# A change to a kernel

A Trainium2 kernel in Tile. Each change is traced through the code before it is run; then its result is given, and at the end why.

## The inputs

From the reference program:

~~~python
D_MODEL = 1024
BATCH = 1
SEQ = 512
DEPTH = 2
DEC_BATCH = 8
DEC_SEQ = 4
PAST_LEN = 2048
PAGE_SIZE = 128
N_MIXERS = 2
N_DELTA_LAYERS = (DEPTH + 1) // 2
N_SWA_LAYERS = DEPTH // 2
DN_QK_HEADS = 8
DN_V_HEADS = 16
DN_V_PER_QK = DN_V_HEADS // DN_QK_HEADS
DN_HEAD_K = 128
DN_HEAD_V = 128
DN_KEY_DIM = DN_QK_HEADS * DN_HEAD_K
DN_VAL_DIM = DN_V_HEADS * DN_HEAD_V
DN_CONV_DIM = 2 * DN_KEY_DIM + DN_VAL_DIM
DN_CONV = 4
DN_CHUNK = 64
DN_IN_DIM = DN_CONV_DIM + DN_VAL_DIM + 2 * DN_V_HEADS
SWA_HEADS = 16
SWA_KV_HEADS = 4
SWA_GROUPS = SWA_HEADS // SWA_KV_HEADS
SWA_HEAD_DIM = 64
SWA_QKV_DIM = (SWA_HEADS + 2 * SWA_KV_HEADS) * SWA_HEAD_DIM
SWA_SCALE = SWA_HEAD_DIM ** -0.5
WINDOW = 128
D_FF = -(-8 * D_MODEL // (3 * 256)) * 256
RMS_EPS = 1e-6
L2_EPS = 1e-6
kernel_name = "hybrid_gdn_swa_sink_alibi_step"
_drawn_inputs = setup_inputs
def setup_inputs(seed: int = 0) -> dict:
    key = jax.random.key(seed)
    ks = jax.random.split(key, 26)
    f32 = jnp.float32
    nrm = lambda k, shape, scale: jax.random.normal(k, shape, f32) * scale
    NA, NB = N_DELTA_LAYERS, N_SWA_LAYERS
    cache_rows = min(WINDOW, PAST_LEN)
    dt = jnp.exp(jax.random.uniform(ks[13], (NA, DN_V_HEADS), f32, math.log(1e-3), math.log(1e-1)))
    return {
        "x_prompt": nrm(ks[0], (BATCH, SEQ, D_MODEL), 1.0),
        "x_sample": nrm(ks[1], (DEC_BATCH, DEC_SEQ, D_MODEL), 1.0),
        "state_conv": nrm(ks[2], (NA, DEC_BATCH, DN_CONV - 1, DN_CONV_DIM), 1.0),
        "state_delta": nrm(ks[3], (NA, DEC_BATCH, DN_V_HEADS, DN_HEAD_K, DN_HEAD_V), 0.5),
        "cache_k": nrm(ks[4], (NB, DEC_BATCH, cache_rows, SWA_KV_HEADS, SWA_HEAD_DIM), 1.0),
        "cache_v": nrm(ks[5], (NB, DEC_BATCH, cache_rows, SWA_KV_HEADS, SWA_HEAD_DIM), 1.0),
        "norm_mix": 1.0 + nrm(ks[6], (DEPTH, D_MODEL), 0.05),
        "norm_ffn": 1.0 + nrm(ks[7], (DEPTH, D_MODEL), 0.05),
        "norm_final": 1.0 + nrm(ks[8], (D_MODEL,), 0.05),
        "dn_w_in": nrm(ks[9], (NA, D_MODEL, DN_IN_DIM), D_MODEL ** -0.5),
        "dn_conv_w": nrm(ks[10], (NA, DN_CONV, DN_CONV_DIM), DN_CONV ** -0.5),
        "dn_a_log": jnp.log(jax.random.uniform(ks[11], (NA, DN_V_HEADS), f32, 1.0, 16.0)),
        "dn_dt_bias": dt + jnp.log(-jnp.expm1(-dt)),
        "dn_norm_w": 1.0 + nrm(ks[12], (NA, DN_HEAD_V), 0.05),
        "dn_w_out": nrm(ks[14], (NA, DN_VAL_DIM, D_MODEL), DN_VAL_DIM ** -0.5),
        "swa_w_qkv": nrm(ks[15], (NB, D_MODEL, SWA_QKV_DIM), D_MODEL ** -0.5),
        "swa_b_qkv": nrm(ks[16], (NB, SWA_QKV_DIM), 0.02),
        "swa_sinks": nrm(ks[17], (NB, SWA_HEADS), 1.0),
        "swa_w_o": nrm(ks[18], (NB, SWA_HEADS * SWA_HEAD_DIM, D_MODEL), (SWA_HEADS * SWA_HEAD_DIM) ** -0.5),
        "swa_b_o": nrm(ks[19], (NB, D_MODEL), 0.02),
        "ffn_w_gu": nrm(ks[20], (DEPTH, D_MODEL, 2 * D_FF), D_MODEL ** -0.5),
        "ffn_w_down": nrm(ks[21], (DEPTH, D_FF, D_MODEL), D_FF ** -0.5),
    }
def setup_inputs(seed=0):
    import zlib
    import numpy as np
    out = dict(_drawn_inputs(seed))
    spreads = {}
    factors = {'swa_b_qkv': 2.82, 'swa_sinks': 3.278, 'swa_b_o': 3.445}
    for name, (base, spread) in spreads.items():
        noise = np.random.default_rng([zlib.crc32(name.encode()), seed]).standard_normal(out[name].shape)
        drawn = base * np.exp(spread * noise) if base else spread * noise
        out[name] = __import__('jax').numpy.asarray(drawn.astype(out[name].dtype))
    for name, factor in factors.items():
        out[name] = (out[name] * factor).astype(out[name].dtype)
    return out
~~~

## The kernel

This version passes the check below. Parts that the changes do not touch are left out, as marked.

~~~python
from contextlib import ExitStack
import numpy as np
import concourse.bass as bass
import concourse.tile as tile
from concourse import mybir
from concourse._compat import with_exitstack
F32 = mybir.dt.float32
F32R = mybir.dt.float32r
BF16 = mybir.dt.bfloat16
AF = mybir.ActivationFunctionType
ALU = mybir.AluOpType
P = 128
SEQ = 512
NB = 8
NT = 4
TOK = SEQ + NB * NT
CUT = 256
HALVES = ((0, CUT), (CUT, TOK))
DM = 1024
KD = DM // P
DFF = 2816
KF = DFF // P
NCH = SEQ // P
CONVW = 3 + SEQ + NB * (3 + NT)
YW = CONVW - 3
YS = 3 + SEQ
EPS = 1e-6
PREB = 2
KQB = 3
ACC, PT = 2, 2
QB = 6
WRAW, WHI = 3, 3
PLAN = ("ba kq0 rn gt t0 p0 v0 s0 m0 kq1 v1 c0 t1 p1 z0 kq2 o0 s1 m1 v2 p2 "
        "c1 t2 z1 o1 kq3 s2 m2 v3 t3 c2 z2 p3 z3 o2 s3 m3 c3 wa wb o3")
PLAN_A = "kv q0 q3 a0 q1 a1 q2 a3 q5 q4 a2 s0 q6 q7 a7 s1 a6 a4 a5 w0 w1"
NEG = -1.0e30
def _layout(fields):
    out, off = {}, 0
    for name, n in fields:
        out[name] = (off, n)
        off += n
    return out, off
PAR, PAR_N = _layout([
# ... lines 44 to 46 left out
KON, KON_N = _layout([
    ("ident", 128), ("delta", 8), ("selba", 32), ("selS", 32), ("selJ", 2), ("partk", 1), ("partu", 1), ("slopes", 4),
])
KG, KG_N = _layout([
    ("maskp", 256), ("masks", 256), ("utri", 128), ("utris", 128), ("onesb", 128), ("sel", 5),
])
KA, KA_N = _layout([("rel", 256), ("rels", 160)])
def hw(f):
    return HALVES[f][1] - HALVES[f][0]
def hc(f):
    return slice(*HALVES[f])
SLOPES = [float(np.float32(2.0 ** (-8.0 * (i + 1) / 16))) for i in range(16)]
# ... lines 59 to 65 left out
):
    nc = tc.nc
    PS = bass.MemoryType.PSUM
    PE, DVE, ACT, POOL = nc.tensor, nc.vector, nc.scalar, nc.gpsimd
    cpool = ctx.enter_context(tc.tile_pool(name="cpool", bufs=1))
    wpool = ctx.enter_context(tc.tile_pool(name="wpool", bufs=2))
    hpool = ctx.enter_context(tc.tile_pool(name="hpool", bufs=1))
    tpool = ctx.enter_context(tc.tile_pool(name="tpool", bufs=2))
    pools = {}
    def psum_pools(stack, **bufs):
        for tag, n in bufs.items():
            pools[tag] = stack.enter_context(tc.tile_pool(name=f"ps_{tag}", bufs=n, space=PS))
    dpool = ctx.enter_context(tc.tile_pool(name="dpool", bufs=2, space=bass.MemoryType.DRAM))
    def bank(tag, name):
        return pools[tag].tile([P, 512], F32, tag=tag, name=name)
    def tmp(tag, name):
        return tpool.tile([P, CONVW + 5], F32, tag=tag, name=name, bufs=3 if tag == "y" else PREB)
    par = cpool.tile([P, PAR_N], F32, name="par")
    kon = cpool.tile([P, KON_N], F32, name="kon")
    ones = cpool.tile([P, P], F32, name="ones")
    DVE.memset(ones, 1.0)
    mhalf = cpool.tile([P, 17], F32, name="mhalf")
    DVE.memset(mhalf, -0.5)
    ACT.activation(cpool.tile([P, 1], F32, name="warm"), ones[:, 0:1], AF.Exp)
    nc.sync.dma_start(par, par_d)
    def pc(name, i=0, n=1):
        o = PAR[name][0]
        return par[:, o + i:o + i + n]
    def kc(name):
        o, w = KON[name]
        return kon[:, o:o + w]
    ident = kc("ident")
    def load_w(src, n, name):
        raw = wpool.tile([P, 512], F32, tag="wraw", name=f"wr_{name}", bufs=WRAW)
        nc.sync.dma_start(raw[:, :n], src)
        return raw
    def split_w(raw, o, n, name):
        hi = wpool.tile([P, 512], F32R, tag="whi", name=f"wh_{name}", bufs=WHI)
        ACT.copy(hi[:, :n], raw[:, o:o + n])
        lo = wpool.tile([P, 512], F32R, tag="wlo", name=f"wl_{name}", bufs=WHI)
        DVE.tensor_tensor(lo[:, :n], raw[:, o:o + n], hi[:, :n], ALU.subtract)
        return hi, lo
    fillers = []
# ... lines 109 to 118 left out
        def run(f, k0, nj, hi, lo, only=None):
            for j in range(nj) if only is None else (only,):
                xh, xl = rhs(k0 + j)
                if fillers and j % 2 == 0:
                    fillers.pop(0)()
                sl = slice(j * m, (j + 1) * m)
                for wi, (wt, xt) in enumerate(((hi, xh), (hi, xl), (lo, xh))):
                    PE.matmul(
                        ps[f][:m, :hw(f)], lhsT=wt[:, sl], rhs=xt[:, hc(f)],
                        start=(k0 + j == 0 and wi == 0), stop=(k0 + j == total - 1 and wi == 2),
                    )
        def split(p):
            if early is not None:
                return early.pop(0)
            k0, nj, raw, o, nm = p
            return (k0, nj, *split_w(raw, o, nj * m, nm))
# ... lines 135 to 146 left out
    def halves(ps, *aps):
        for f in range(2):
            yield (ps[f][:, :hw(f)], *(ap[:, hc(f)] for ap in aps))
    h_hi, h_lo = {}, {}
    st = {}
    def norm_sq(idx, kt, xt):
        if kt == 0:
            st["ss"] = (tmp("y", "ss0")[:, :TOK] if idx == 0 else ss1) if idx < 2 else npool.tile([P, TOK], F32, tag="ss", name=f"ss{idx}")
            ACT.activation(st["ss"], xt, AF.Square)
        else:
            sq = tmp("pre", f"sq{idx}_{kt}")
            ACT.activation(sq[:, :TOK], xt, AF.Square)
            DVE.tensor_tensor(st["ss"], st["ss"], sq[:, :TOK], ALU.add)
    def norm_split(idx, kt, xt):
        hi = hpool.tile([P, TOK], F32R, tag=f"hh{kt}", name=f"hh{idx}_{kt}")
        lo = hpool.tile([P, TOK], F32R, tag=f"hl{kt}", name=f"hl{idx}_{kt}")
        nw = pc("norm", idx * 8 + kt)
        ACT.activation(hi, xt, AF.Identity, scale=nw)
        DVE.scalar_tensor_tensor(lo, xt, nw, hi, ALU.mult, ALU.subtract)
        h_hi[kt], h_lo[kt] = hi, lo
    def norm_feed(idx, kt, xt):
        norm_split(idx, kt, xt)
        norm_sq(idx, kt, xt)
    def rsqrt_col(out, v, n):
        POOL.tensor_tensor(out, v, mhalf[:, :n], ALU.pow)
    def rstd_rows(sums, idx, pool, ctag, rtag, dg, r=None, fs=(0, 1)):
# ... lines 173 to 180 left out
        v = pool.tile([P, n], F32, tag="nv", name=f"nv{idx}_{fs[0]}")
        DVE.tensor_scalar(v, pcol[:, 0:n], 1.0 / DM, EPS, ALU.mult, ALU.add)
        y = pool.tile([P, n], F32, tag="ny", name=f"ny{idx}_{fs[0]}")
# ... lines 184 to 196 left out
    def norm_rstd(idx, ctag="pt", rtag="sc"):
        dg = npool.tile([P, 6, P], F32, tag="ndg", name=f"ndg{idx}")
        r = npool.tile([P, TOK], F32, tag="rstd", name=f"rstd{idx}")
        return rstd_rows([st["ss"]], idx, npool, ctag, rtag, dg, r)
    def hrhs(k):
        return h_hi[k], h_lo[k]
    ogsc = dpool.tile([KD, P, TOK], F32, tag="ogsc", name="ogsc", bufs=1)
    nc.scalar.dma_start(kon, kon_d)
    with ExitStack() as gctx:
        psum_pools(gctx, acc=3, t=2, c=2, v=1)
        with tc.tile_pool(name="x0", bufs=1) as npool:
# ... lines 208 to 210 left out
            for kt in range(KD):
                xt = npool.tile([P, TOK], F32, name=f"x0_{kt}")
# ... lines 213 to 217 left out
        def renorm(tiles, rstd0):
            for kt, hn in enumerate(tiles):
                (nc.sync if kt % 2 else nc.scalar).dma_start(hn, xT[:, kt, :])
                (DVE if kt % 2 else POOL).tensor_tensor(hn, hn, rstd0, ALU.mult)
            for kt, hn in enumerate(tiles):
                hi = hpool.tile([P, TOK], F32R, tag=f"hh{kt}", name=f"hh0n_{kt}")
                lo = hpool.tile([P, TOK], F32R, tag=f"hl{kt}", name=f"hl0n_{kt}")
                ACT.mul(hi, hn, pc("norm", kt))
                DVE.scalar_tensor_tensor(lo, hn, pc("norm", kt), hi, ALU.mult, ALU.subtract)
                h_hi[kt], h_lo[kt] = hi, lo
        xsc = [dpool.tile([KD, P, TOK], F32, tag=f"xsc{i}", name=f"xsc{i}", bufs=1) for i in range(3)]
        def w_out_pass(i, ops):
            k0, n = ((0, 8), (8, 4), (12, 4))[i]
            for m in range(KD):
                xt = tmp("y", f"xr{i}_{m}")[:, :TOK]
                nc.sync.dma_start(xt, xsc[i - 1][m] if i else xT[:, m, :])
                ps = dense(w_out[m][:, k0 * P:(k0 + n) * P], f"wo{i}_{m}", lambda k: ops[k], [n])
                for p, xi in halves(ps, xt):
                    DVE.tensor_tensor(xi, p, xi, ALU.add)
                nc.sync.dma_start(xsc[i][m], xt)
                if i == 2:
                    norm_feed(1, m, xt)
        def w_out_first():
            ops = []
            for kt in range(KD):
                og = tmp("y", f"ogl{kt}")[:, :TOK]
                nc.sync.dma_start(og, ogsc[kt])
                hi = hpool.tile([P, TOK], F32R, tag=f"hh{kt}", name=f"oh{kt}")
                lo = hpool.tile([P, TOK], F32R, tag=f"hl{kt}", name=f"ol{kt}")
                ACT.copy(hi, og)
                DVE.tensor_tensor(lo, og, hi, ALU.subtract)
                ops.append((hi, lo))
            w_out_pass(0, ops)
        ops, ss1 = gdn(gctx, tc, locals())
        w_out_pass(2, ops)
    npool = ctx.enter_context(tc.tile_pool(name="npool", bufs=1))
    xpool = ctx.enter_context(tc.tile_pool(name="xpool", bufs=1))
    x = [xpool.tile([P, TOK], F32, name=f"x{kt}") for kt in range(KD)]
    def ffn(layer, nidx):
        with ExitStack() as fctx:
            psum_pools(fctx, sc=2, pt=1, acc=5)
            apool = fctx.enter_context(tc.tile_pool(name=f"apool{layer}", bufs=1))
# ... lines 260 to 264 left out
            for i in range(KF):
# ... lines 266 to 276 left out
                hi = apool.tile([P, TOK], F32R, name=f"ah{layer}_{i}")
                lo = apool.tile([P, TOK], F32R, name=f"al{layer}_{i}")
# ... lines 279 to 292 left out
    def finish(src, ah, al):
        m = KD - 1
        wh, wl = [], []
        for i, k in enumerate(range(0, KF, 4)):
            n = min(4, KF - k) * P
            raw = load_w(src[:, k * P:k * P + n], n, f"wdl{i}")
            wh.append(hpool.tile([P, TOK], F32R, tag=f"hh{i}", name=f"wdlh{i}"))
            wl.append(hpool.tile([P, TOK], F32R, tag=f"hl{i}", name=f"wdll{i}"))
# ... lines 301 to 303 left out
        for f in range(2):
# ... lines 305 to 310 left out
            with tc.high_priority():
# ... lines 312 to 314 left out
                dg = npool.tile([P, 6, P], F32, tag="ndg", name=f"ndg4_{f}")
# ... lines 316 to 332 left out
def gdn(ctx, tc, env):
    nc, PE, DVE, ACT, POOL = (env[k] for k in ("nc", "PE", "DVE", "ACT", "POOL"))
    tmp, bank, dense, halves = (env[k] for k in ("tmp", "bank", "dense", "halves"))
    pc, kc, ident, ones, hrhs, rsqrt_col = (env[k] for k in ("pc", "kc", "ident", "ones", "hrhs", "rsqrt_col"))
    fillers = env["fillers"]
    dpool, ogsc = env["dpool"], env["ogsc"]
    w_in, w_ba, sconv, sdelta = env["w_in"], env["w_ba"], env["sconv"], env["sdelta"]
    cs_out, sp_out, ss_out, kg_d = env["cs_out"], env["sp_out"], env["ss_out"], env["kg_d"]
    c1 = ctx.enter_context(tc.tile_pool(name="g1", bufs=1))
    maskp = c1.tile([P, 256], BF16, name="maskp")
    masks = c1.tile([P, 256], BF16, name="masks")
    sel = c1.tile([68, 5], F32R, name="sel")
    identr = c1.tile([P, P], BF16, name="identr")
    dnw = c1.tile([P, 1], F32, name="dnw")
    DVE.tensor_scalar(dnw, pc("dnw"), 0.5, None, ALU.mult)
    delta = kc("delta")
    N = 68
    col = {}
    def newcol(name, n=N):
        col[name] = c1.tile([P, n], F32, name=f"c_{name}")
        return col[name]
    p2 = ctx.enter_context(tc.tile_pool(name="g2", bufs=2))
    def big(tag, name, bufs, dt=F32, rows=P):
        return p2.tile([rows, 1024], dt, tag=tag, name=name, bufs=bufs)
    rstd0 = env["rstd_rows"](
        [env["st"]["ss"]], 0, p2, "v", "t", big("sub", "ndg0", 3).rearrange("p (a b) -> p a b", b=P)[:, :6],
        p2.tile([P, TOK], F32, tag="z", name="rstd0", bufs=4))
    def proj_ba():
        ps = dense(w_ba, "wba", hrhs, [8], m=32, kouter=True, early=env["w_ba0"])
        baT = p2.tile([P, TOK], F32, tag="z", name="baT", bufs=4)[:32]
        for p, o in halves(ps, baT):
            ACT.copy(o, p[:32])
        return baT
    def gates(baT):
        kg = p2.tile([P, 16, P], F32, tag="BA", name="kg", bufs=4).rearrange("p a b -> p (a b)")
        nc.scalar.dma_start(kg[:, :KG_N], kg_d)
        def kgc(name):
            o, w = KG[name]
            return kg[:, o:o + w]
        packs = []
        def small(n):
            if not packs or packs[-1][1] + n > 512:
                t = p2.tile([P, 4, P], F32, tag="Vb", name=f"gk{len(packs)}", bufs=6)
                packs.append([t.rearrange("p a b -> p (a b)"), 0])
            t, o = packs[-1]
            packs[-1][1] = o + n
            return t[:, o:o + n]
        ACT.copy(maskp, kgc("maskp"))
# ... lines 381 to 393 left out
        X = small(2 * N)
# ... lines 395 to 411 left out
        s2 = small(2 * N)
# ... lines 413 to 438 left out
        G = newcol("G")
        DVE.tensor_copy(G, gp[:, 0:N])
        GL = small(N)
# ... lines 442 to 449 left out
        DVE.tensor_scalar(newcol("bh"), beta, 0.5, None, ALU.mult)
    def conv_silu(m, slot, cso, scst, emit, r=None):
        ps = dense(w_in[m], f"win{m}", hrhs, [8])
        pre = tmp("pre", f"pre{m}")
# ... lines 454 to 471 left out
        def srows(t):
            return t[:, YS:CONVW].rearrange("p (b t) -> p b t", t=3 + NT)[:, :, :NT]
        return emit(th, y, srows(th), srows(y))
    def sil(out, th, y):
        DVE.scalar_tensor_tensor(out, th, 1.0, y, ALU.add, ALU.mult)
    def hv(t):
        return t.rearrange("p (h c) -> p h c", h=4)
    class Grp:
        pass
    def open_group(g):
        q = Grp()
        q.g = g
        q.cso = p2.tile([P, 8, 27], F32, tag="cso", name=f"cso{g}", bufs=1)
        q.scst = p2.tile([P, 8, 24], F32, tag="scst", name=f"scst{g}", bufs=1)
        nc.sync.dma_start(q.scst, sconv[:, 8 * g:8 * g + 8])
        return q
    def proj_kq(q):
        g = q.g
        kq = p2.tile([P, 2, NCH, 2, P], F32, tag="KQ", name=f"KQ{g}", bufs=KQB)
        q.KQ = [kq[:, 0], kq[:, 1]]
        q.O = kq
        q.KQS = p2.tile([P, 2, P], F32, tag="KQS", name=f"KQS{g}")
        kqsv = q.KQS.rearrange("p c (h b t) -> p c h b t", h=4, t=NT)
        for kind in range(2):
            for j in range(2):
                def emit(th, y, ths, ys, j=j, kind=kind):
                    sil(q.KQ[j][:, :, kind, :], th[:, :SEQ].rearrange("p (n c) -> p n c", n=NCH),
                        y[:, :SEQ].rearrange("p (n c) -> p n c", n=NCH))
                    for i in range(2):
                        sil(kqsv[:, kind, 2 * j + i], ths, ys)
                conv_silu((8 if kind == 0 else 0) + 2 * g + j, 2 * kind + j, q.cso, q.scst, emit,
                          rstd0 if g == 0 else None)
    def tphase(q):
        g, KQ, KQS = q.g, q.KQ, q.KQS
        ssk = p2.tile([P, 9], F32, tag="ssk", name=f"ssk{g}")
        ssq = q.ssq = p2.tile([P, 9], F32, tag="ssq", name=f"ssq{g}", bufs=3)
        q.Kt = big("Kt", f"Kt{g}", 2).rearrange("p (j n c) -> p j n c", j=2, n=NCH)
        for j in range(2):
            for kind in range(2):
# ... lines 511 to 513 left out
                for n in range(NCH):
                    junk = p2.tile([P, P], BF16, tag="junk", bufs=1, name=f"jk{g}_{j}_{kind}_{n}")
# ... lines 516 to 520 left out
        q.KtS = p2.tile([P, P], F32, tag="KtS", name=f"KtS{g}", bufs=1)
        for kind in range(2):
            PE.transpose(pt[:, kind * P:(kind + 1) * P], KQS[:, kind, :], ident)
        for kind in range(2):
            junk = p2.tile([P, P], BF16, tag="junk", bufs=1, name=f"jks{g}_{kind}")
# ... lines 526 to 530 left out
        rk = p2.tile([P, 9], F32, tag="rk", name=f"rk{g}")
        rsqrt_col(rk, ssk, 9)
        lk = p2.tile([P, 9], F32, tag="lk", name=f"lk{g}")
        ACT.activation(lk, ssk, AF.Ln)
        def pcol(name):
            return col[name][:, 0:64].rearrange("p (n h) -> p n h", h=16)[:, :, 4 * g:4 * g + 4]
        def bc(t, j):
            return t[:, 4 * j:4 * j + 4].unsqueeze(2).to_broadcast([P, NCH, 2])
        cbk = q.cbk = p2.tile([P, 17], F32, tag="cbk", name=f"cbk{g}")
        ckd = q.ckd = p2.tile([P, 17], F32, tag="ckd", name=f"ckd{g}")
        R = p2.tile([P, 34], F32, tag="R", name=f"R{g}")
# ... lines 542 to 548 left out
        Rh = p2.tile([P, 34], F32R, tag="Rh", name=f"Rh{g}")
        DVE.tensor_copy(Rh, R)
        RR = p2.tile([P, 68], F32, tag="RR", name=f"RR{g}")
        RRv = RR[:, 0:64].rearrange("p (n l r) -> p n l r", n=NCH, l=2)
        def v8(t):
            return t[:, 0:32].rearrange("p (n r) -> p n r", n=NCH)
# ... lines 555 to 571 left out
        D1 = dpool.tile([4, NCH, 4, 32, 32], F32, tag="D1", name=f"D1_{g}")
        for hf in range(2):
            ba = p2.tile([P, 2, 4, 2, P], F32, tag="BA", name=f"BA{g}_{hf}", bufs=4)
            q.BA.append(ba)
            for n2 in range(2):
# ... lines 577 to 581 left out
                for j in range(2):
# ... lines 583 to 587 left out
                    for i in range(2):
                        h = 2 * j + i
                        e = p2.tile([P, 256], F32, tag="E", name=f"E{g}_{n}_{h}", bufs=2)
# ... lines 591 to 595 left out
            for b in range(4):
                bs = slice(32 * b, 32 * b + 32)
                nc.sync.dma_start(
                    D1[b, 2 * hf:2 * hf + 2].rearrange("n h s c -> s (n h) c"),
                    ba[bs, :, :, 0, bs].rearrange("p n h c -> p (n h) c"),
                )
        pes = bank("t", f"pes{g}")
        PE.matmul(pes[:, 0:256], lhsT=sel[:, 4:5].to_broadcast([68, P]), rhs=bd[:, 0:2].rearrange("p a b -> p (a b)"),
                  start=True, stop=False)
        PE.matmul(pes[:, 0:256], lhsT=identr, rhs=masks, start=False, stop=True)
        PE.matmul(pes[:, 256:512], lhsT=KQS[:, 0, :], rhs=KQS.rearrange("p a b -> p (a b)"), start=True, stop=True)
        es = p2.tile([P, 256], F32, tag="E", name=f"Es{g}", bufs=2)
        ACT.activation(es, pes[:, 0:256], AF.Exp, bias=col["nG"][:, 64 + g:65 + g])
        BAs = q.BAs = p2.tile([P, 2, P], F32, tag="BAs", name=f"BAs{g}")
        DVE.scalar_tensor_tensor(BAs.rearrange("p a b -> p (a b)"), pes[:, 256:512], rk[:, 8:9], es, ALU.mult, ALU.mult)
        Lb = big("sub", f"Lb{g}", 3)
        nc.sync.dma_start(Lb, D1.rearrange("b n h s c -> (b n h) (s c)").unsqueeze(0).to_broadcast([2, 64, 1024]))
        Lb = Lb.rearrange("p (s c) -> p s c", s=32)
        TU = big("sub", f"Tn{g}", 3)
        Tn = TU[:, :512].rearrange("p (s c) -> p s c", s=32)
# ... lines 616 to 618 left out
        for j in range(31):
            r_, w = 31 - j, j // 2 + 1
            tt = p2.tile([P, 136], F32, tag="subt", name=f"subt{g}_{j}", bufs=1)
            tv = tt[:, :r_ * w].rearrange("p (a b) -> p a b", b=w)
            POOL.tensor_tensor(tv, Lb[:, j, j + 1:32].unsqueeze(2).to_broadcast([P, r_, w]),
                              Tn[:, j, 0:w].unsqueeze(1).to_broadcast([P, r_, w]), ALU.mult)
            POOL.tensor_tensor(Tn[:, j + 1:32, 0:w], Tn[:, j + 1:32, 0:w], tv, ALU.subtract)
        Tt = Lb.rearrange("p s c -> p (s c)")[:, :512].rearrange("p (c s) -> p c s", s=32)
        DVE.tensor_copy(Tt, Tn.rearrange("p a b -> p b a"))
        D2 = dpool.tile([2, 4, NCH, 4, 32, 32], F32, tag="D2", name=f"D2_{g}")
# ... lines 629 to 632 left out
        TU = TU.rearrange("p (u c) -> p u c", c=64)
# ... lines 634 to 644 left out
        MT = p2.tile([P, P], F32, tag="s128", name=f"MT{g}", bufs=3)
# ... lines 646 to 648 left out
        Mn = p2.tile([P, P], F32, tag="s128", name=f"Mn{g}", bufs=3)
# ... lines 650 to 652 left out
        M1 = p2.tile([P, P], F32, tag="s128", name=f"M1{g}", bufs=3)
# ... lines 654 to 656 left out
        q.TTs = p2.tile([P, P], F32, tag="TTs", name=f"TTs{g}")
# ... lines 658 to 660 left out
    def merge(q):
        g, TU = q.g, q.TU
        for hf in range(2):
            ba = q.BA[hf]
            us = [(n2, h, 8 * hf + 4 * n2 + h) for n2 in range(2) for h in range(4)]
            def plain(t):
                return t.rearrange("p (b k c) -> p b c k", k=2, c=16)
            W1 = p2.tile([P, 8, 32], F32, tag="E", name=f"W1{g}_{hf}", bufs=2)
# ... lines 669 to 681 left out
            def v8c(t):
                return t.rearrange("p (n h c) -> p n h c", n=2, h=4)
            ACT.copy(ba[0:32, :, :, 0, 32:64], v8c(py[0:32, 0:256]))
            ACT.copy(TU[32:64, 8 * hf:8 * hf + 8, 0:32].rearrange("p u (k c) -> p u c k", k=2),
                     py[32:64, 0:256].rearrange("p (u c k) -> p u c k", u=8, k=2))
            ACT.copy(ba[64:96, :, :, 0, 96:128], v8c(py[64:96, 0:256]))
            pw2 = bank("v", f"pw2{g}_{hf}")
            for i, (n2, h, u_) in enumerate(us):
                c = slice(i * 64, i * 64 + 64)
                PE.matmul(pw2[64:128, c], lhsT=ba[0:64, n2, h, 0, 64:128], rhs=plain(TU[0:64, u_, :]), start=True, stop=True)
            W2 = p2.tile([P, 8, 64], F32, tag="un", name=f"W2{g}_{hf}", bufs=1)
            ACT.mul(W2[64:128].rearrange("p h c -> p (h c)"), pw2[64:128, 0:512], -1.0)
            py2 = bank("v", f"py2{g}_{hf}")
            for i, (n2, h, u_) in enumerate(us):
                c = slice(i * 64, i * 64 + 64)
                PE.matmul(py2[0:64, c], lhsT=W2[64:128, i, :], rhs=ba[64:128, n2, h, 0, 64:128], start=True, stop=True)
            ACT.copy(ba[0:64, :, :, 0, 64:128], v8c(py2[0:64, 0:512]))
    def proj_v(q):
        g = q.g
        q.Vb = [p2.tile([P, 4, P], F32, tag="Vb", name=f"Vb{g}_{n}", bufs=6) for n in range(NCH)]
        q.VS = p2.tile([P, 4, NB, NT], F32, tag="VS", name=f"VS{g}")
        for h in range(4):
            def emit(th, y, ths, ys):
                sil(q.VS[:, h], ths, ys)
                sil(y[:, :SEQ], th[:, :SEQ], y[:, :SEQ])
                return y
            VT = conv_silu(16 + 4 * g + h, 4 + h, q.cso, q.scst, emit)
            pv = bank("v", f"pv{g}_{h}")
            for n in range(NCH):
                PE.transpose(pv[:, n * P:(n + 1) * P], VT[:, n * P:(n + 1) * P], ident)
            for n in range(NCH):
                cc = n * 16 + 4 * g + h
                ACT.mul(q.Vb[n][:, h, :], pv[:, n * P:(n + 1) * P], col["bh"][:, cc:cc + 1])
        nc.gpsimd.dma_start(cs_out[:, 8 * g:8 * g + 8], q.cso)
    def chain(q):
        g, KQ = q.g, q.KQ
        S = p2.tile([P, 4, P], F32, tag="S", name=f"S{g}", bufs=1)
        def outputs(n, un):
            Of = q.O[:, :, n].rearrange("p j i c -> p j (i c)")
            po = bank("c", f"po{g}_{n}")
            for h in range(4):
                PE.matmul(po[:, h * P:(h + 1) * P], lhsT=q.BA[n // 2][:, n % 2, h, 1, :], rhs=un[:, h], start=True, stop=True)
            pov = po.rearrange("p (j c) -> p j c", j=2)
            if n > 0:
                DVE.tensor_tensor(Of, pov, Of, ALU.add)
            else:
                ACT.copy(Of, pov)
        for n in range(NCH):
            V = q.Vb[n]
            Kd = p2.tile([P, 4, P], F32, tag="Kd", name=f"Kd{g}_{n}", bufs=1)
# ... lines 732 to 751 left out
            un = p2.tile([P, 4, P], F32, tag="un", name=f"un{g}_{n}", bufs=1)
            ACT.copy(un.rearrange("p a b -> p (a b)"), pu)
            pS = bank("c", f"pS{g}_{n}")
            for h in range(4):
                PE.matmul(pS[:, h * P:(h + 1) * P], lhsT=Kd[:, h, :], rhs=un[:, h], start=True, stop=True)
            if n > 0:
                for h in range(4):
                    cc = n * 16 + 4 * g + h
                    DVE.scalar_tensor_tensor(S[:, h], S[:, h], col["eGl"][:, cc:cc + 1], pS[:, h * P:(h + 1) * P],
                                             ALU.mult, ALU.add)
            else:
                DVE.tensor_copy(S.rearrange("p a b -> p (a b)"), pS)
            outputs(n, un)
        nc.gpsimd.dma_start(sp_out[4 * g:4 * g + 4].rearrange("h k v -> k h v"), S)
    def states(q):
        g, KQS = q.g, q.KQS
        Sg = q.Sg = [p2.tile([P, 16, P], F32, tag="Sg", name=f"Sg{g}_{i}", bufs=2) for i in range(2)]
        for i in range(2):
            nc.sync.dma_start(Sg[i], sdelta[g, :, 16 * i:16 * i + 16])
        kqp = p2.tile([P, 3, 2, P], BF16, tag="kqp", name=f"kqp{g}", bufs=1)
        rem = p2.tile([P, 2, P], F32, tag="E", name=f"kqr{g}", bufs=2)
        ACT.copy(kqp[:, 0], KQS)
        DVE.tensor_tensor(rem, KQS, kqp[:, 0], ALU.subtract)
        ACT.copy(kqp[:, 1], rem)
        DVE.tensor_tensor(kqp[:, 2], rem, kqp[:, 1], ALU.subtract)
        kqi = kqp.rearrange("p r c (i t) -> p r c i t", t=NT)
        q.pks = [bank("c", f"pks{g}_{f}") for f in range(2)]
        def product(i):
            f, j = i // 16, i % 16
            out = q.pks[f][:, 24 * j:24 * j + 24].rearrange("p (r c t) -> p r c t", r=3, t=NT)
            def go():
                if j % 8 == 0:
                    S = Sg[f][:, j:j + 8]
                    r1 = p2.tile([P, 8, P], F32, tag="sub", name=f"r1{g}_{i}", bufs=3)
                    r2 = p2.tile([P, 8, P], BF16, tag="r2", name=f"r2{g}_{i}", bufs=1)
                    top = [t.rearrange("p i c -> p (i c)").bitcast(BF16).rearrange("p (i c k) -> p i c k", i=8, k=2)[:, :, :, 1]
                           for t in (S, r1)]
                    DVE.tensor_tensor(r1, S, top[0], ALU.subtract)
                    DVE.tensor_tensor(r2, r1, top[1], ALU.subtract)
                    q.parts = (top[0], top[1], r2)
                for n, t in enumerate(q.parts):
                    PE.matmul(out[:, 0:3 - n], lhsT=t[:, j % 8], rhs=kqi[:, 0:3 - n, :, i, :],
                              start=j + n == 0, stop=j == 15 and n == 2)
            return go
        fillers.extend(product(i) for i in range(32))
    def parts(name, rows, part, work, out, g):
        dr = dpool.tile([32, 4, P], F32, tag=name, name=f"{name}d{g}")
        nc.sync.dma_start(dr.rearrange("m h c -> h m c"), rows)
        rep, hi = work[:, :512], work[:, 512:]
        for d in range(4):
            nc.sync.dma_start(rep[32 * d:32 * d + 32], dr[8 * d:8 * d + 8].rearrange("m h c -> m (h c)")
                              .unsqueeze(0).to_broadcast([4, 8, 512]))
        ACT.copy(hi.bitcast(F32R), rep)
        DVE.scalar_tensor_tensor(out, hi, kc(part), rep, ALU.mult, ALU.subtract)
        return out
    def sample(q):
        while fillers:
            fillers.pop(0)()
        g, Sg = q.g, q.Sg
        ksT = p2.tile([P, 256], F32, tag="E", name=f"ksT{g}", bufs=2)
        for f in range(2):
            kv = ksT.rearrange("p (c f i t) -> p f c i t", c=2, f=2, t=NT)[:, f]
            pv = q.pks[f][:, :384].rearrange("p (i r c t) -> p r c i t", r=3, c=2, t=NT)
            ACT.copy(kv, pv[:, 0])
            for r in range(1, 3):
                DVE.tensor_tensor(kv, pv[:, r], kv, ALU.add)
        pk2 = bank("c", f"pk2{g}")
        PE.transpose(pk2[:, 0:P], q.VS.rearrange("p h b t -> p (h b t)"), ident)
        for kind in range(2):
            PE.transpose(pk2[:, (1 + kind) * P:(2 + kind) * P], ksT[:, kind * P:(kind + 1) * P], ident)
        rs = p2.tile([P, P], F32, tag="s128", name=f"rs{g}", bufs=3)
        ACT.mul(rs, pk2[:, 0:P], col["bh"][:, 64 + g:65 + g])
        DVE.scalar_tensor_tensor(rs, pk2[:, P:2 * P], q.cbk[:, 16:17], rs, ALU.mult, ALU.add)
        Os = q.Os = p2.tile([P, P], F32, tag="Os", name=f"Os{g}", bufs=1)
        ACT.mul(Os, pk2[:, 2 * P:3 * P], col["eG"][:, 64 + g:65 + g])
        pus = bank("c", f"pus{g}")
        PE.matmul(pus[:, 0:P], lhsT=q.TTs, rhs=rs, start=True, stop=True)
        us = p2.tile([P, P], F32, tag="s128", name=f"us{g}", bufs=3)
        ACT.copy(us, pus[:, 0:P])
        pos = bank("c", f"pos{g}")
        PE.matmul(pos[:, 0:P], lhsT=q.BAs[:, 1, :], rhs=us, start=True, stop=True)
        DVE.tensor_tensor(Os, pos[:, 0:P], Os, ALU.add)
        us2 = p2.tile([P, P], F32, tag="s128", name=f"us2{g}", bufs=3)
        ACT.mul(us2, us, q.ckd[:, 16:17])
        work = big("sub", f"wk{g}", 3)
        kp = parts("ks", q.KtS, "partk", work, p2.tile([P, 512], F32R, tag="Kd", name=f"kp{g}", bufs=1), g)
        up = parts("us", us2, "partu", work, p2.tile([P, 512], F32R, tag="un", name=f"up{g}", bufs=1), g)
        Ue = big("sub", f"Ue{g}", 3, F32R).rearrange("p (h j c) -> p h j c", h=4, j=2)
        for j in range(2):
            ACT.mul(Ue[:, :, j], up.rearrange("p (h c) -> p h c", h=4), kc("selJ")[:, j:j + 1])
        for f in range(2):
            for d in range(4):
                rows = slice(32 * d, 32 * d + 32)
                pS = bank("c", f"pSs{g}_{f}_{d}")
                for h in (2 * f, 2 * f + 1):
                    PE.matmul(pS[:, (h % 2) * 256:(h % 2 + 1) * 256], lhsT=kp[rows, h * P:(h + 1) * P],
                              rhs=Ue[rows, h].rearrange("p j c -> p (j c)"), start=True, stop=True)
                for b in range(4):
                    i = (b // 2) * 8 + 2 * d + b % 2
                    s_ = Sg[f][:, i]
                    DVE.scalar_tensor_tensor(s_, s_, col["eGlS"][:, g * 32 + 16 * f + i:g * 32 + 16 * f + i + 1],
                                             pS[:, b * P:(b + 1) * P], ALU.mult, ALU.add)
        for i in range(2):
            nc.gpsimd.dma_start(ss_out[g, :, 16 * i:16 * i + 16], Sg[i])
    spare = []
    def proj_z(q):
        g = q.g
        q.z = []
        if g == 2:
            spare.append(p2.tile([P, 2 * P * 8], F32, tag="KQ", name="zk", bufs=KQB))
        for h in range(4):
            ps = dense(w_in[32 + 4 * g + h], f"wz{g}_{h}", hrhs, [8])
            th = tmp("pre", f"zt{g}_{h}")[:, :TOK]
            if g == 3 and h < 3:
                z = spare[0][:, h * TOK:(h + 1) * TOK]
            else:
                z = p2.tile([P, TOK], F32, tag="z", name=f"z{g}_{h}", bufs=4)
            for p, t, o in halves(ps, th, z):
                ACT.activation(t, p, AF.Tanh, scale=0.5)
                DVE.scalar_tensor_tensor(o, t, 1.0, p, ALU.add, ALU.mult)
            q.z.append(z)
    def out(q):
        g = q.g
        if g < 3:
            sso = p2.tile([P, 17], F32, tag="sso", name=f"sso{g}")
            for n in range(NCH):
                for h in range(4):
                    junk = p2.tile([P, P], BF16, tag="junk", bufs=1, name=f"jo{g}_{n}_{h}")
                    ACT.activation(junk, q.O[:, h // 2, n, h % 2], AF.Square, accum_out=sso[:, n * 4 + h:n * 4 + h + 1])
            junk = p2.tile([P, P], BF16, tag="junk", bufs=1, name=f"jos{g}")
# ... lines 882 to 887 left out
            ro = p2.tile([P, 17], F32, tag="ro", name=f"ro{g}")
# ... lines 889 to 892 left out
            oTs = p2.tile([P, P], F32, tag="s128", name=f"oTs{g}", bufs=3)
            ACT.copy(oTs, pTs[:, 0:P])
            for h in range(4):
                pT = bank("c", f"pT{g}_{h}")
                for n in range(NCH):
                    O = q.O[:, h // 2, n, h % 2]
# ... lines 899 to 903 left out
        else:
            sso = p2.tile([P, 17], F32, tag="sso", name=f"sso{g}")
            ro = p2.tile([P, 17], F32, tag="ro", name=f"ro{g}")
            junk = p2.tile([P, P], BF16, tag="junk", bufs=1, name=f"jos{g}")
# ... lines 908 to 913 left out
            oTs = p2.tile([P, P], F32, tag="s128", name=f"oTs{g}", bufs=3)
# ... lines 915 to 917 left out
            for n in range(NCH):
                c4, cols = slice(4 * n, 4 * n + 4), slice(n * P, (n + 1) * P)
                for h in range(4):
                    junk = p2.tile([P, P], BF16, tag="junk", bufs=1, name=f"jo{g}_{n}_{h}")
# ... lines 922 to 927 left out
                for h in range(4):
                    O = q.O[:, h // 2, n, h % 2]
# ... lines 930 to 939 left out
        for tag, n in (("KQ", KQB), ("BA", 4), ("BA", 4)):
            t = p2.tile([P, 2 * P * 8], F32R, tag=tag, name=f"og{g}_{len(places)}", bufs=n)
# ... lines 942 to 951 left out
    def renormed():
        tiles = []
        for i in range(2):
            t = p2.tile([P, 16, P], F32, tag="BA", name=f"xn{i}", bufs=4).rearrange("p a b -> p (a b)")
            tiles += [t[:, k * TOK:(k + 1) * TOK] for k in range(3)]
        env["renorm"](tiles + [p2.tile([P, TOK], F32, tag="z", name=f"xnz{i}", bufs=4) for i in range(2)], rstd0)
# ... lines 958 to 975 left out
    return groups[3].ops, p2.tile([P, TOK], F32, tag="z", name="ss1", bufs=4)
def attention(tc, env):
    nc, PE, DVE, ACT, POOL = (env[k] for k in ("nc", "PE", "DVE", "ACT", "POOL"))
    tmp, bank, dense, halves = (env[k] for k in ("tmp", "bank", "dense", "halves"))
# ... lines 980 to 983 left out
    with ExitStack() as ctx:
        env["psum_pools"](ctx, acc=ACC, sc=2, pt=PT, po=1, sp=1)
        c1 = ctx.enter_context(tc.tile_pool(name="a1", bufs=1))
        p2 = ctx.enter_context(tc.tile_pool(name="a2", bufs=2))
        rstd = env["norm_rstd"](2, "po", "pt")
        ka = c1.tile([P, KA_N], F32, name="ka")
        nc.sync.dma_start(ka, ka_d)
        biass = c1.tile([P, 4, 160], F32, name="biass")
        for kv in range(4):
            DVE.tensor_scalar(biass[:, kv], ka[:, 256:416], kc("slopes")[:, kv:kv + 1], None, ALU.mult)
        kT = c1.tile([P, 2, TOK], F32, name="kT")
        kh = c1.tile([P, 2, 2, SEQ], F32R, name="kh")
        kl = c1.tile([P, 2, 2, SEQ], F32R, name="kl")
        for c in range(2):
            POOL.memset(kl[64 * c:64 * c + 64, 1 - c].bitcast(F32).rearrange("p a s -> p (a s)"), 0.0)
        bqs = c1.tile([P, 8], F32, name="bqs")
        DVE.tensor_scalar(bqs, pc("bqkv", 0, 8), 0.125, None, ALU.mult)
        vt = c1.tile([P, 5, 256], F32, name="vt")
        qd = c1.tile([P, 2, 2, NB, 4, NT], F32, name="qd")
        POOL.memset(qd.rearrange("p a c b g t -> p (a c b g t)"), 0.0)
        ops = {}
        def operand(qi):
            if qi not in ops:
                if qi < 4:
                    ops[qi] = [c1.tile([P, TOK], F32R, name=f"ao{r}{qi}") for r in "hl"]
                else:
                    ops[qi] = [hpool.tile([P, TOK], F32R, tag=f"h{r}{qi}", name=f"ao{r}{qi}") for r in "hl"]
            return ops[qi]
        def proj(m, out, scale=None, tag="acc"):
            ps = dense(w_qkv[m], f"wqkv{m}", hrhs, [8], tag=tag)
            t = tmp("pre", f"qkv{m}")[:, :TOK]
            for p, o, r in halves(ps, t, rstd):
                DVE.tensor_tensor(o, p, r, ALU.mult)
            if scale is None:
                DVE.tensor_scalar(out, t, pc("bqkv", m), None, ALU.add)
            else:
                ACT.activation(out, t, AF.Identity, bias=bqs[:, m:m + 1], scale=scale)
        q_ = {}
        def upper(t, name):
            hi = p2.tile([P, SEQ], F32R, tag="hi", name=f"hi{name}", bufs=1)
            ACT.copy(hi, t)
            return hi
        def spread(out, t, d):
            (nc.sync if d else nc.scalar).dma_start(out.bitcast(F32), t.bitcast(F32))
# ... lines 1028 to 1049 left out
        def proj_q(qi):
            a, g = qi // 4, qi % 4
            q = p2.tile([P, TOK], F32, tag="q", name=f"q{qi}")
            proj(qi, q, 0.125)
            qp = q_[qi] = p2.tile([P, 2, SEQ], F32R, tag="qp", name=f"qp{qi}", bufs=QB)
# ... lines 1055 to 1062 left out
        def prompt(qi):
            a, g = qi // 4, qi % 4
            q = q_[qi]
            bias = p2.tile([P, 2, 256], F32, tag="bias", name=f"bias{qi}")
            for c in range(2):
                DVE.tensor_scalar(bias[:, c], ka[:, 0:256], SLOPES[(2 * a + c) * 4 + g], None, ALU.mult)
            s = p2.tile([P, 2, NCH, 256], F32, tag="s", name=f"s{qi}")
            mx = p2.tile([P, 2, NCH], F32, tag="mx", name=f"mx{qi}")
            es = p2.tile([P, 2, NCH], F32, tag="es", name=f"es{qi}")
            sm = p2.tile([P, 2, NCH], F32, tag="sm", name=f"sm{qi}")
# ... lines 1073 to 1099 left out
            for n in range(NCH):
                ptp = bank("pt", f"ptp{qi}_{n}")
                pT = p2.tile([P, 2, 256], F32, tag="pT", name=f"pT{qi}_{n}")
# ... lines 1103 to 1117 left out
        def sample(a):
            ckT = p2.tile([P, NB, P], F32, tag="ckT", name=f"ckT{a}", bufs=1)
            nc.sync.dma_start(ckT, ckT_d[:, a])
            cv = p2.tile([P, NB, P], F32, tag="cv", name=f"cv{a}", bufs=1)
# ... lines 1122 to 1128 left out
            sT = p2.tile([P, 2 * P], F32, tag="sT", name=f"sT{a}", bufs=1)
# ... lines 1130 to 1135 left out
            ss = p2.tile([P, 2, 160], F32, tag="ssm", name=f"ssm{a}", bufs=1)
            m1 = p2.tile([P, 2], F32, tag="m1", name=f"m1{a}")
            m2 = p2.tile([P, 2], F32, tag="m2", name=f"m2{a}")
# ... lines 1139 to 1145 left out
            e1 = p2.tile([P, 2], F32, tag="e1", name=f"e1{a}")
# ... lines 1147 to 1149 left out
            l1 = p2.tile([P, 2], F32, tag="l1", name=f"l1{a}")
# ... lines 1151 to 1160 left out
            pTs = p2.tile([P, 2 * P], F32, tag="pTs", name=f"pTs{a}", bufs=1)
            pTn = p2.tile([32, 2 * P], F32, tag="pTn", name=f"pTn{a}", bufs=1)
# ... lines 1163 to 1173 left out
            os_ = p2.tile([P, NB, 4, NT], F32, tag="os", name=f"os{a}")
# ... lines 1175 to 1224 left out
    same = (s // NT) == (t // NT)
# ... lines 1226 to 1242 left out
    rn = tq[:, None] - (kk % NT)[None]
    rn = np.where((bq[:, None] == (kk // NT)[None]) & (rn >= 0), -rn, NEG)
    c["rels"] = np.concatenate([rc, rn], 1)
    def pack(fields, n):
        out = np.zeros((P, n), np.float32)
        for name, (o, w) in fields.items():
            out[:, o:o + w] = c[name]
        return out
    return pack(KON, KON_N), pack(KG, KG_N), pack(KA, KA_N)
def _pack(a):
    A = {k: np.asarray(v) for k, v in a.items()}
# ... lines 1254 to 1258 left out
    def put(name, v):
        o, w = PAR[name]
        par[:, o:o + w] = v
# ... lines 1262 to 1274 left out
    def cols68(v):
        pr = np.broadcast_to(np.tile(v, NCH), (P, 64))
        sm = np.repeat(v.reshape(4, 4).T, 32, axis=0)
        return np.concatenate([pr, sm], 1)
# ... lines 1279 to 1287 left out
    def wt(w):
        k, n = w.shape
        return w.reshape(k // P, P, n // P, P).transpose(2, 1, 0, 3).reshape(n // P, P, k)
# ... lines 1291 to 1299 left out
def _slots():
    return [m for g in range(4) for m in
            [8 + 2 * g, 9 + 2 * g, 2 * g, 2 * g + 1] + [16 + 4 * g + h for h in range(4)]]
def _head_perm():
    p = []
    for a in range(2):
        for g in range(4):
            for c in range(2):
                h = (2 * a + c) * 4 + g
                p.append(np.arange(h * 64, h * 64 + 64))
    return np.concatenate(p)
_ORDER = ["xT", "par", "kon", "kg", "ka", "sconv", "sdelta", "ckT", "cv",
          "w_in", "w_ba", "w_out", "w_qkv", "w_o", "w_gu", "w_dn"]
_OUT = [("yT", (P, KD, TOK)), ("cs", (P, 32, 27)), ("sp", (16, P, P)), ("ss", (4, P, 32, P)),
# ... lines 1314 to 1322 left out
    def kv(t):
        t = t.reshape(2, 64, 2, P + 32).transpose(3, 2, 0, 1).reshape(P + 32, 4, 64)
        return t[:P].reshape(1, 1, P, 4, 64), t[P:].reshape(1, NB, NT, 4, 64)
    kp, ks = kv(o["kT"])
# ... lines 1327 to 1329 left out
def kernel(**inputs):
# ... lines 1331 to 1335 left out
    for name in _ORDER:
        a = packed[name]
        arrays[f"in_{name}"] = a
        args.append(nc.dram_tensor(f"in_{name}", a.shape, mybir.dt.from_np(a.dtype), kind="ExternalInput").ap())
    for name, shape in _OUT:
        args.append(nc.dram_tensor(f"out_{name}", shape, F32, kind="ExternalOutput").ap())
# ... lines 1342 to 1347 left out
~~~

## The check

Each version is built for the chip and then run in the instruction-level simulator with its race detector on. The run must end, and the outputs must be finite and agree with the reference within bounds. A version can fail by a data race, a semaphore race, a deadlock, NaN or inf, wrong values, a read of memory that it has not written, or a refusal by the build. The simulator fills memory that was never written with NaN and refuses most reads of bytes that still belong to an earlier tile. Tile gives a tile its slot at its first write; tiles of one tag take their slots in the order in which the code first writes them, while other ready work may be reordered; a deadlock over slots is found when the kernel is built.

## Change 1, to the kernel above

~~~diff
--- before.py
+++ after.py
@@ -26,12 +26,13 @@
 YS = 3 + SEQ
 EPS = 1e-6
 PREB = 2
+SGB = 2
 KQB = 3
 ACC, PT = 2, 2
 QB = 6
 WRAW, WHI = 3, 3
-PLAN = ("ba kq0 rn gt t0 p0 v0 s0 m0 kq1 v1 c0 t1 p1 z0 kq2 o0 s1 m1 v2 p2 "
-        "c1 t2 z1 o1 kq3 s2 m2 v3 t3 c2 z2 p3 z3 o2 s3 m3 c3 wa wb o3")
+PLAN = ("ba kq0 rn gt t0 p0 kq1 v0 s0 m0 t1 p1 c0 z0 v1 kq2 o0 s1 m1 t2 "
+        "p2 c1 z1 v2 kq3 o1 s2 m2 t3 c2 z2 v3 p3 z3 o2 s3 m3 c3 wa wb o3")
 PLAN_A = "kv q0 q3 a0 q1 a1 q2 a3 q5 q4 a2 s0 q6 q7 a7 s1 a6 a4 a5 w0 w1"
 NEG = -1.0e30
 def _layout(fields):
@@ -372,7 +373,7 @@
         packs = []
         def small(n):
             if not packs or packs[-1][1] + n > 512:
-                t = p2.tile([P, 4, P], F32, tag="Vb", name=f"gk{len(packs)}", bufs=6)
+                t = p2.tile([P, 4, P], F32, tag="Vb", name=f"gk{len(packs)}", bufs=8)
                 packs.append([t.rearrange("p a b -> p (a b)"), 0])
             t, o = packs[-1]
             packs[-1][1] = o + n
@@ -481,8 +482,8 @@
     def open_group(g):
         q = Grp()
         q.g = g
-        q.cso = p2.tile([P, 8, 27], F32, tag="cso", name=f"cso{g}", bufs=1)
-        q.scst = p2.tile([P, 8, 24], F32, tag="scst", name=f"scst{g}", bufs=1)
+        q.cso = p2.tile([P, 8, 27], F32, tag="cso", name=f"cso{g}", bufs=2)
+        q.scst = p2.tile([P, 8, 24], F32, tag="scst", name=f"scst{g}", bufs=2)
         nc.sync.dma_start(q.scst, sconv[:, 8 * g:8 * g + 8])
         return q
     def proj_kq(q):
@@ -609,7 +610,8 @@
         BAs = q.BAs = p2.tile([P, 2, P], F32, tag="BAs", name=f"BAs{g}")
         DVE.scalar_tensor_tensor(BAs.rearrange("p a b -> p (a b)"), pes[:, 256:512], rk[:, 8:9], es, ALU.mult, ALU.mult)
         Lb = big("sub", f"Lb{g}", 3)
-        nc.sync.dma_start(Lb, D1.rearrange("b n h s c -> (b n h) (s c)").unsqueeze(0).to_broadcast([2, 64, 1024]))
+        for k in range(2):
+            nc.sync.dma_start(Lb[64 * k:64 * k + 64], D1.rearrange("b n h s c -> (b n h) (s c)"))
         Lb = Lb.rearrange("p (s c) -> p s c", s=32)
         TU = big("sub", f"Tn{g}", 3)
         Tn = TU[:, :512].rearrange("p (s c) -> p s c", s=32)
@@ -698,7 +700,7 @@
             ACT.copy(ba[0:64, :, :, 0, 64:128], v8c(py2[0:64, 0:512]))
     def proj_v(q):
         g = q.g
-        q.Vb = [p2.tile([P, 4, P], F32, tag="Vb", name=f"Vb{g}_{n}", bufs=6) for n in range(NCH)]
+        q.Vb = [p2.tile([P, 4, P], F32, tag="Vb", name=f"Vb{g}_{n}", bufs=8) for n in range(NCH)]
         q.VS = p2.tile([P, 4, NB, NT], F32, tag="VS", name=f"VS{g}")
         for h in range(4):
             def emit(th, y, ths, ys):
@@ -763,11 +765,15 @@
                 DVE.tensor_copy(S.rearrange("p a b -> p (a b)"), pS)
             outputs(n, un)
         nc.gpsimd.dma_start(sp_out[4 * g:4 * g + 4].rearrange("h k v -> k h v"), S)
+    def by_two(ap, d):
+        return ap.rearrange("p (h d j) c -> p d h (j c)", h=4, d=4)[:, d]
+    def load_states(q, d, why):
+        S = p2.tile([P, 8, P], F32, tag="Sg", name=f"Sg{why}{q.g}_{d}", bufs=SGB)
+        nc.sync.dma_start(S.rearrange("p (h j) c -> p h (j c)", h=4), by_two(sdelta[q.g], d))
+        return S
     def states(q):
         g, KQS = q.g, q.KQS
-        Sg = q.Sg = [p2.tile([P, 16, P], F32, tag="Sg", name=f"Sg{g}_{i}", bufs=2) for i in range(2)]
-        for i in range(2):
-            nc.sync.dma_start(Sg[i], sdelta[g, :, 16 * i:16 * i + 16])
+        Sg = {}
         kqp = p2.tile([P, 3, 2, P], BF16, tag="kqp", name=f"kqp{g}", bufs=1)
         rem = p2.tile([P, 2, P], F32, tag="E", name=f"kqr{g}", bufs=2)
         ACT.copy(kqp[:, 0], KQS)
@@ -777,11 +783,13 @@
         kqi = kqp.rearrange("p r c (i t) -> p r c i t", t=NT)
         q.pks = [bank("c", f"pks{g}_{f}") for f in range(2)]
         def product(i):
-            f, j = i // 16, i % 16
+            f, j, d = i // 16, i % 16, i % 8 // 2
+            if i // 8 == 0 and i % 2 == 0:
+                Sg[d] = load_states(q, d, "p")
             out = q.pks[f][:, 24 * j:24 * j + 24].rearrange("p (r c t) -> p r c t", r=3, t=NT)
             def go():
-                if j % 8 == 0:
-                    S = Sg[f][:, j:j + 8]
+                if i // 8 == 0 and i % 2 == 0:
+                    S = Sg[d]
                     r1 = p2.tile([P, 8, P], F32, tag="sub", name=f"r1{g}_{i}", bufs=3)
                     r2 = p2.tile([P, 8, P], BF16, tag="r2", name=f"r2{g}_{i}", bufs=1)
                     top = [t.rearrange("p i c -> p (i c)").bitcast(BF16).rearrange("p (i c k) -> p i c k", i=8, k=2)[:, :, :, 1]
@@ -790,10 +798,10 @@
                     DVE.tensor_tensor(r2, r1, top[1], ALU.subtract)
                     q.parts = (top[0], top[1], r2)
                 for n, t in enumerate(q.parts):
-                    PE.matmul(out[:, 0:3 - n], lhsT=t[:, j % 8], rhs=kqi[:, 0:3 - n, :, i, :],
+                    PE.matmul(out[:, 0:3 - n], lhsT=t[:, i // 8 * 2 + i % 2], rhs=kqi[:, 0:3 - n, :, i, :],
                               start=j + n == 0, stop=j == 15 and n == 2)
             return go
-        fillers.extend(product(i) for i in range(32))
+        fillers.extend(product(8 * h + 2 * d + j) for d in range(4) for h in range(4) for j in range(2))
     def parts(name, rows, part, work, out, g):
         dr = dpool.tile([32, 4, P], F32, tag=name, name=f"{name}d{g}")
         nc.sync.dma_start(dr.rearrange("m h c -> h m c"), rows)
@@ -807,7 +815,7 @@
     def sample(q):
         while fillers:
             fillers.pop(0)()
-        g, Sg = q.g, q.Sg
+        g = q.g
         ksT = p2.tile([P, 256], F32, tag="E", name=f"ksT{g}", bufs=2)
         for f in range(2):
             kv = ksT.rearrange("p (c f i t) -> p f c i t", c=2, f=2, t=NT)[:, f]
@@ -839,20 +847,19 @@
         Ue = big("sub", f"Ue{g}", 3, F32R).rearrange("p (h j c) -> p h j c", h=4, j=2)
         for j in range(2):
             ACT.mul(Ue[:, :, j], up.rearrange("p (h c) -> p h c", h=4), kc("selJ")[:, j:j + 1])
-        for f in range(2):
-            for d in range(4):
-                rows = slice(32 * d, 32 * d + 32)
+        for d in range(4):
+            rows = slice(32 * d, 32 * d + 32)
+            S = load_states(q, d, "s")
+            for f in range(2):
                 pS = bank("c", f"pSs{g}_{f}_{d}")
                 for h in (2 * f, 2 * f + 1):
                     PE.matmul(pS[:, (h % 2) * 256:(h % 2 + 1) * 256], lhsT=kp[rows, h * P:(h + 1) * P],
                               rhs=Ue[rows, h].rearrange("p j c -> p (j c)"), start=True, stop=True)
                 for b in range(4):
-                    i = (b // 2) * 8 + 2 * d + b % 2
-                    s_ = Sg[f][:, i]
-                    DVE.scalar_tensor_tensor(s_, s_, col["eGlS"][:, g * 32 + 16 * f + i:g * 32 + 16 * f + i + 1],
+                    i, s_ = 8 * (2 * f + b // 2) + 2 * d + b % 2, S[:, 4 * f + b]
+                    DVE.scalar_tensor_tensor(s_, s_, col["eGlS"][:, g * 32 + i:g * 32 + i + 1],
                                              pS[:, b * P:(b + 1) * P], ALU.mult, ALU.add)
-        for i in range(2):
-            nc.gpsimd.dma_start(ss_out[g, :, 16 * i:16 * i + 16], Sg[i])
+            nc.gpsimd.dma_start(by_two(ss_out[g], d), S.rearrange("p (h j) c -> p h (j c)", h=4))
     spare = []
     def proj_z(q):
         g = q.g
~~~

### Trace

**1. The hunks.**
- Constants: `SGB = 2` is new. `PLAN` is reordered: kq(g+1) now precedes v(g) for group 0, t(g+1) and p(g+1) precede c(g), and v(g+1) follows c(g).
- `small`, `proj_v`: tag "Vb" goes from 6 to 8 slots of [P,4,P] fp32.
- `open_group`: tags "cso" and "scst" go from 1 to 2 slots.
- `Lb`: one broadcast DMA from `D1` becomes two DMAs of 64 partitions each.
- `by_two`, `load_states`: new views of `sdelta[g]` and `ss_out[g]`. Tag "Sg" is now [P,8,P] with 2 slots.
- `states`: four loads per group, a new order of products into the `pks` banks (tag "c", 2 banks), and a new `lhsT` index.
- `sample`: `q.Sg` is removed, the loops are swapped, states are reloaded per d, and there is one store per d.

**2. SBUF space.** Per partition, "Sg" falls from 2×8192 to 2×4096 bytes (−8192). "Vb" gains 2×2048 (+4096), "cso" gains 8×27×4 = 864 and "scst" gains 768. The net change is about −2464 bytes, so the pool shrinks.

**3. `Lb`.** The view `(b n h) (s c)` has 4×4×4 = 64 rows of 1024. k=0 fills partitions 0–63 and k=1 fills 64–127. The destinations are disjoint and cover the same bytes as the old broadcast.

**4. `by_two` shapes.** `ss_out[g]` is [P,32,P], and i = 8h+2d+j. For fixed h and d, j has stride 128 and c has stride 1, so `(j c)` merges into 256 contiguous elements. After `[:, d]` the view is [P,4,256], which matches `S.rearrange("p (h j) c -> p h (j c)", h=4)`. Row 2h+j of S holds state 8h+2d+j. In `go`, `i // 8 * 2 + i % 2` is 2h+j. For example i=19 has h=2, d=1, j=1 and reads row 5, which holds state 16+2+1 = 19.

**5. `Sg[d]` timing in the code.** `fillers.extend` consumes the generator at once, so all four `load_states(q, d, "p")` are written inside `states`, at i = 0, 2, 4, 6. The first `go` of each d-block has h=0, j=0, so `q.parts` is set before the seven other products of that block use it.

**6. Four loads on two slots: is there a cycle?** Load d=2 needs the slot of d=0. That slot is freed when `go` 0's two DVE subtractions and the eight products reading `top[0]`, a view of S, have finished. Those `go` calls run as fillers in later `dense` calls, at even j, so 4 per half and about 8 per call with [8].
- After s0 come m0, t1, p1, then c0. After s1 come m1, t2, p2, c1. After s2 come m2, t3, c2.
- Load d=2 is written before the weight loads on `nc.sync`, but its tag differs from "wraw", so other ready work may pass it. The "Sg" tag alone gives no cycle, as long as the products can run.

**7. Can the products run? Tag "c" has 2 banks.** `states` creates `pks0_0` and `pks0_1`, but a slot is given at the first write, which is the matmul inside `go`. The question is what the letters s, m and c mean and where the fillers drain. The dispatch lines (958–975) are left out.
- There are nine group functions, and the letters are kq, t, p, v, s, m, c, z, o.
- In the passing plan, "p0 v0 s0 m0": `sample` reads `q.VS` and `q.TTs`, so s after v and p fits s = `sample`. It drains with `while fillers`.
- `states` must then come before a dense-heavy step, most naturally attached to p, so that v's four `dense` calls supply 4×8 = 32 filler places. That count matches the 32 products.
- Step 6's reading of s as `states` is therefore corrected: the products start at p (or t), and `sample` is s.

**8. New plan under that reading.** Group 0 runs p0 kq1 v0 s0: the fillers run in kq1 and `sample` frees both banks by reading `pv`.
- Group 1 runs p1 c0 z0 v1 kq2 o0 s1. `chain` c0 takes "c" banks before any filler is written, because it has no printed `dense` call. z0 then writes both `pks1` banks (32 places), which hold both slots until s1.
- o0 lies between them, and `out` has `pT = bank("c", f"pT{g}_{h}")`. If `states` is issued with p, `pT0_0` needs a slot while both are held. Their release needs `ACT.copy(kv, pv[:, 0])` in s1.
- That copy needs `ksT` on tag "E", and not `pT`. Since other ready work may be reordered, s1's reads can go first, provided the earlier "E" tiles are released.
- The next "c" tile in code order is `pT0_0`, then `pk2`. This can resolve. The passing plan has "p1 z0 kq2 o0 s1", the same shape, but the argument rests on the `ksT` reads not depending on o0.
- Where `states` is actually called is not printed.

**9. PSUM flags under the new order.** `start=j + n == 0` is true for i=0 in bank 0 and for i=16 in bank 1. The d=0 order is 0, 1, 8, 9, 16, 17, 24, 25.
- i=0 is the first write to bank 0, and i=16 is the first write to bank 1.
- By the Trainium skill, "PSUM — Partial Sum Buffer", the first flag clears the bits of the whole bank. Later groups in disjoint columns overwrite on their first matmul and add afterwards.
- The columns 24j..24j+24 are disjoint. n=0 writes all 24, and n=1 and n=2 add onto the first 16 and the first 8.
- `stop` falls on j=15: the d=3 order is 6, 7, 14, 15, 22, 23, 30, 31, so i=15 and i=31 are last in their banks. The interleaved banks are separate tiles, and all 384 columns of each are written.

**10. `sample` update.** For bank f, column block b is head 2f+b//2 and j = b%2. The index `i = 8*(2f+b//2)+2d+b%2` equals the old 16f+i. The row `4f+b` = 2(2f+b//2)+b%2 = 2h+j. For f=1, d=3, b=3 this gives i=31 and row 7. All eight rows are loaded, updated and then stored. The four stores cover disjoint states, all 32 of them. The "s" loads follow the four "p" loads, whose readers precede `ksT`.

**11. Other tags under the new plan.**
- "cso": group 0 is stored at the end of v0 and group 1 opens at kq1, so two are live. v1 precedes kq2 and v2 precedes kq3.
- "Kt" (2 slots) holds groups g and g+1 across c(g). t2 follows c0.
- "BA" (4 slots): t1 comes before c0, which makes four live. t2 follows c0.
- "KQ" (3 slots): kq2 joins O0 and KQ1. kq3 precedes o1, but O0 was freed at o0. `spare` is first written in z3, when O2 and KQ3 are live and O1 was freed at o1.
- "KtS" (1 slot) is read in s(g), and t1, t2 and t3 follow s0, s1 and s2.
- "TTs", "BAs", "cbk" and "ckd" have 2 slots each. "ssq" has 3: t3 follows o1.
- "sub" (3 slots): TU1 is live from t1 to m1, beside r1, `work` and `Ue`. In code order the readers of the r1 tiles come before `work` is written, so the peak is three.
- "KQS" and "VS" have 2 slots, each freed by s(g).

**12. Weighing.** No printed line gives a wrong index, an unwritten read or a flag fault. The remaining exposure is a slot deadlock from the four early "Sg" loads on two slots, or from tag "c" around o0. Both resolve through readers that do not depend on the blocked write. The riskiest new access is the interleaved accumulation into `pks`, closed by `start=j + n == 0` landing on the first write of each bank. A pass is forecast, with deadlock the next most likely outcome.

Verdict before the run: it passes the check (chance of passing: 62 in 100).

### Result

The version passed the check. It also gave the right result on a Trainium2 chip.

## Why change 1 passed

A near version failed with a data race:

~~~text
PsumBankConflict: PSUM bank conflict (core 0): PE WRITE(pSs0_0_0_1905) and the earlier PE WRITE(pSs0_0_0_1905) both use PSUM bank 6, partitions 0-31, and nothing orders them: the earlier instruction is PE instruction #1154 and engine PE is only synchronized with PE instructions through #1131. PSUM collision: two Tensor Engine matmuls from different row tiles (stationary operands at SBUF partitions 0 and 32, tiling mode 32x128) write the same PSUM bank quadrant (partitions 0-127 and 0-127) without ordering. The PE array runs different row tiles of one tiling mode concurrently; on trn2 this is NRT error 1004 (PSUM_COLLISION) at 4 or more fp32 columns per matmul and silently wrong sums at 1-2 c [cut]
~~~

From that version to this one (the hunks that bear on the fault; 2 others are left out):

~~~diff
--- before.py
+++ after.py
@@ -766,7 +766,9 @@
             outputs(n, un)
         nc.gpsimd.dma_start(sp_out[4 * g:4 * g + 4].rearrange("h k v -> k h v"), S)
-    def load_states(q, h, why):
-        S = p2.tile([P, 8, P], F32, tag="Sg", name=f"Sg{why}{q.g}_{h}", bufs=SGB)
-        nc.sync.dma_start(S, sdelta[q.g, :, 8 * h:8 * h + 8])
+    def by_two(ap, d):
+        return ap.rearrange("p (h d j) c -> p d h (j c)", h=4, d=4)[:, d]
+    def load_states(q, d, why):
+        S = p2.tile([P, 8, P], F32, tag="Sg", name=f"Sg{why}{q.g}_{d}", bufs=SGB)
+        nc.sync.dma_start(S.rearrange("p (h j) c -> p h (j c)", h=4), by_two(sdelta[q.g], d))
         return S
     def states(q):
@@ -846,17 +848,17 @@
         for j in range(2):
             ACT.mul(Ue[:, :, j], up.rearrange("p (h c) -> p h c", h=4), kc("selJ")[:, j:j + 1])
-        for h in range(4):
-            S = load_states(q, h, "s")
-            for d0 in (0, 2):
-                pS = bank("c", f"pSs{g}_{h}_{d0}")
-                for d in (d0, d0 + 1):
-                    rows = slice(32 * d, 32 * d + 32)
-                    PE.matmul(pS[:, (d - d0) * 256:(d - d0 + 1) * 256], lhsT=kp[rows, h * P:(h + 1) * P],
+        for d in range(4):
+            rows = slice(32 * d, 32 * d + 32)
+            S = load_states(q, d, "s")
+            for f in range(2):
+                pS = bank("c", f"pSs{g}_{f}_{d}")
+                for h in (2 * f, 2 * f + 1):
+                    PE.matmul(pS[:, (h % 2) * 256:(h % 2 + 1) * 256], lhsT=kp[rows, h * P:(h + 1) * P],
                               rhs=Ue[rows, h].rearrange("p j c -> p (j c)"), start=True, stop=True)
                 for b in range(4):
-                    i = 2 * d0 + b
-                    DVE.scalar_tensor_tensor(S[:, i], S[:, i], col["eGlS"][:, g * 32 + 8 * h + i:g * 32 + 8 * h + i + 1],
+                    i, s_ = 8 * (2 * f + b // 2) + 2 * d + b % 2, S[:, 4 * f + b]
+                    DVE.scalar_tensor_tensor(s_, s_, col["eGlS"][:, g * 32 + i:g * 32 + i + 1],
                                              pS[:, b * P:(b + 1) * P], ALU.mult, ALU.add)
-            nc.gpsimd.dma_start(ss_out[g, :, 8 * h:8 * h + 8], S)
+            nc.gpsimd.dma_start(by_two(ss_out[g], d), S.rearrange("p (h j) c -> p h (j c)", h=4))
     spare = []
     def proj_z(q):
~~~

The exposed place is the state update in `sample`, where two 32-row matmuls share one `pS` bank. The Trainium skill, "PSUM — Partial Sum Buffer", states that different row tiles must not write one bank at the same time, and the message states the same rule.

The near version loaded states per head and ran `for d in (d0, d0 + 1)` with `rows` set inside that loop. For h=0, d0=0, the tile `pSs0_0_0` took `kp[0:32]` and then `kp[32:64]`. These are the message's "stationary operands at SBUF partitions 0 and 32". The column ranges 0–256 and 256–512 were disjoint, which does not protect, since both wrote partitions 0–127 of bank 6.

This version sets `rows = slice(32 * d, 32 * d + 32)` outside the f loop and varies only `h in (2 * f, 2 * f + 1)` within a tile, so both writers of a bank use one row tile. The original kernel was protected by the same grouping. The next d takes a new `pS`, either the other bank or a slot released after its DVE readers.

`by_two` lets the smaller tile fit that grouping: row 2h+j holds state 8h+2d+j, read as `S[:, 4 * f + b]`. The near version on a chip: not run.

The trace in hindsight. Step 10 covered the deciding loop and its indices recount correctly (i=31, row 7), but it never asked whether both matmuls into `pS` share a row tile. Step 12 therefore ranked the `pks` accumulation as riskiest and missed the hazard that broke the near version.

Step 1 is false in part: "t(g+1) and p(g+1) precede c(g)". The plan has "t3 c2 z2 v3 p3", so p3 follows c2. Step 6 is false in one detail: only the first subtraction reads `S`; the second reads `r1` and `top[1]`, a view of `r1`. Step 8 is false in its order of "c" tiles: `out` takes at least four, `pT0_0` to `pT0_3` among them, before `pk2`, and the line that makes `pTs` is not printed.

Steps 6, 7 and 8 rested on left-out lines (filler places in `dense`, the plan dispatch, where `states` is called), as did the lifetimes in step 11. The pass settles the deadlock doubts on "Sg" and "c"; the chip result supports step 9's flags.

To carry over. When loops around matmuls with partition-sliced operands (`kp[rows]`, 32 rows) are reordered, check that all matmuls of one tiling mode writing one PSUM bank quadrant start at the same SBUF partition, or are ordered by a wait or an explicit drain. Disjoint columns of the bank do not separate different row tiles.
